# A change to a kernel

A Trainium2 kernel in Tile. Each change is traced through the code before it is run; then its result is given, and at the end why.

## The inputs

From the reference program:

~~~python
D_MODEL = 1024
BATCH = 1
SEQ = 1024
DEPTH = 1
N_MIXERS = 2
FNET_GROUPS = 8
FNET_GROUP_DIM = D_MODEL // FNET_GROUPS
DIFF_HEADS = 8
DK = D_MODEL // (2 * DIFF_HEADS)
DV = 2 * DK
QK_WIDTH = DIFF_HEADS * 2 * DK
V_WIDTH = DIFF_HEADS * DV
Q_BLOCK = 128
ALIBI_MAX_BIAS = 8.0
D_FF = 2816
CONV_WIDTH = 3
LN_EPS = 1e-5
ALPHA = (2.0 * DEPTH) ** 0.25
BETA = (8.0 * DEPTH) ** -0.25
kernel_name = "hybrid_fnet_diffattn_encoder"
_drawn_inputs = setup_inputs
def setup_inputs(seed: int = 0) -> dict:
    key = jax.random.key(seed)
    keys = iter(jax.random.split(key, 64))
    def nrm(shape, scale):
        return jax.random.normal(next(keys), shape, jnp.float32) * scale
    def gain(n):
        return 1.0 + nrm((n,), 0.02)
    d = {}
    d["x"] = nrm((BATCH, SEQ, D_MODEL), 1.0)
    d["c"] = nrm((BATCH, D_MODEL), 1.0)
    def ada(prefix):
        d[prefix + "ada_w"] = nrm((D_MODEL, 6 * D_MODEL), 0.5 * D_MODEL ** -0.5)
        d[prefix + "ada_b"] = nrm((6 * D_MODEL,), 0.01)
    def ln(name):
        d[name + "_g"] = gain(D_MODEL)
        d[name + "_b"] = nrm((D_MODEL,), 0.01)
    def ffn(prefix):
        d[prefix + "ffn_w_up"] = nrm((D_MODEL, 2 * D_FF), BETA * D_MODEL ** -0.5)
        d[prefix + "ffn_conv_w"] = nrm((CONV_WIDTH, 2 * D_FF), CONV_WIDTH ** -0.5)
        d[prefix + "ffn_conv_b"] = nrm((2 * D_FF,), 0.01)
        d[prefix + "ffn_w_down"] = nrm((D_FF, D_MODEL), BETA * D_FF ** -0.5)
    ada("l0_")
    d["l0_fnet_w_out"] = nrm((D_MODEL, D_MODEL), BETA * D_MODEL ** -0.5)
    ln("l0_ln_mix")
    ffn("l0_")
    ln("l0_ln_ffn")
    ada("l1_")
    w_qk = nrm((D_MODEL, 2 * QK_WIDTH), D_MODEL ** -0.5)
    w_v = nrm((D_MODEL, V_WIDTH), BETA * D_MODEL ** -0.5)
    d["l1_attn_w_in"] = jnp.concatenate([w_qk, w_v], axis=1)
    d["l1_attn_lambda_q1"] = nrm((DK,), 0.1)
    d["l1_attn_lambda_k1"] = nrm((DK,), 0.1)
    d["l1_attn_lambda_q2"] = nrm((DK,), 0.1)
    d["l1_attn_lambda_k2"] = nrm((DK,), 0.1)
    d["l1_attn_subln_g"] = gain(DV)
    d["l1_attn_w_out"] = nrm((V_WIDTH, D_MODEL), BETA * V_WIDTH ** -0.5)
    ln("l1_ln_mix")
    ffn("l1_")
    ln("l1_ln_ffn")
    return d
def setup_inputs(seed=0):
    import zlib
    import numpy as np
    out = dict(_drawn_inputs(seed))
    spreads = {}
    factors = {'l0_ada_b': 8.0,
     'l0_ln_mix_g': 7.338,
     'l0_ln_mix_b': 14.852,
     'l0_ffn_conv_b': 64.0,
     'l0_ln_ffn_g': 8.004,
     'l0_ln_ffn_b': 16.336,
     'l0_ffn_w_up': 3.813,
     'l0_ffn_conv_w': 3.782,
     'l0_ffn_w_down': 3.751}
    for name, (base, spread) in spreads.items():
        noise = np.random.default_rng([zlib.crc32(name.encode()), seed]).standard_normal(out[name].shape)
        drawn = base * np.exp(spread * noise) if base else spread * noise
        out[name] = __import__('jax').numpy.asarray(drawn.astype(out[name].dtype))
    for name, factor in factors.items():
        out[name] = (out[name] * factor).astype(out[name].dtype)
    return out
~~~

## The kernel

This version passes the check below.

~~~python
import math
from contextlib import ExitStack
import concourse.bass as bass
import concourse.tile as tile
from concourse import mybir
from concourse._compat import with_exitstack
F32 = mybir.dt.float32
F32R = mybir.dt.float32r
AF = mybir.ActivationFunctionType
ALU = mybir.AluOpType
MS = bass.MemoryType
S = 1024
D = 1024
F = 2816
NB = F // 128
KT = D // 128
ALPHA = 2.0 ** 0.25
EPS = 1e-5
HALF_DC = 0.5 * S / math.sqrt(S * 128.0)
IN_NAMES = (
    "x", "xm", "c", "ada_w", "ada_b", "ada_b2", "w_ab", "w_ny", "mix_g", "mix_b", "w_up", "cw",
    "w_down", "ffn_g", "ffn_b", "dft_seq", "dft_ch", "ny_ch", "ny_mask", "ident",
)
@with_exitstack
def encoder_layer(ctx: ExitStack, tc: tile.TileContext, I, out: bass.AP):
    nc = tc.nc
    act, dve, pool, pe, sp = nc.scalar, nc.vector, nc.gpsimd, nc.tensor, nc.sync
    cp = ctx.enter_context(tc.tile_pool(name="cp", bufs=1))
    sm = ctx.enter_context(tc.tile_pool(name="sm", bufs=6))
    big = ctx.enter_context(tc.tile_pool(name="big", bufs=1))
    dram = ctx.enter_context(tc.tile_pool(name="dram", bufs=1, space=MS.DRAM))
    def slot(i, shape, dt, name):
        return big.tile([128] + list(shape), dt, tag=f"s{i}", name=name)
    x1d = dram.tile([S, D], F32, name="x1d")
    gd = dram.tile([NB, 128, S], F32, name="gd")
    def split(hi, lo, src):
        act.activation(hi, src, AF.Copy)
        dve.tensor_tensor(lo, src, hi, ALU.subtract)
    mhalf = cp.tile([128, 1], F32, name="mhalf")
    pool.memset(mhalf, -0.5)
    ccol = cp.tile([128, KT], F32, name="ccol")
    sp.dma_start(ccol, I["c"])
    pairs = ((0, 4), (2, 6), (1, 5), (3, 7))
    xt = [None] * 8
    for pr in pairs:
        for t in pr[::-1]:
            xt[t] = slot(t, [D], F32, f"x{t}")
            sp.dma_start(xt[t], I["x"][128 * t : 128 * t + 128, :])
    stage_c1 = []
    for i in range(3):
        r = slot(36 + i, [2, 512], F32, f"c1raw{i}")
        sp.dma_start(r, I["dft_seq"][i])
        stage_c1.append(r)
    sel = cp.tile([128, 4, 128], F32, tag="sel", name="sel")
    pool.memset(sel, 0.0)
    for i in range(4):
        pool.memset(sel[32 * i : 32 * i + 1, i, :], 1.0)
    ca = cp.tile([128, KT], F32, name="ca")
    act.activation(ca, ccol, AF.Silu)
    cb = cp.tile([128, KT, 32], F32, name="cb")
    dve.tensor_copy(cb, ca.unsqueeze(2).broadcast_to([128, KT, 32]))
    psA = tc.tile_pool(name="psA", bufs=1, space=MS.PSUM)
    ps = psA.__enter__()
    def bank(i, name, shape=(512,)):
        return ps.tile([128] + list(shape), F32, tag=f"b{i}", name=name)
    mod_r, mod_c = {}, {}
    n_aw = [0]
    def ada_load(sec, part=0, parts=1):
        n = 1024 // parts
        abt = cp.tile([128, 256], F32, tag="abt", bufs=2, name=f"abt{sec}_{part}")
        sp.dma_start(abt[:, : n // 4], I["ada_b"][sec] if parts == 1 else I["ada_b2"][sec, part])
        ws = []
        c0 = 1024 * sec + n * part
        for i in range(KT // parts):
            w = slot((31, 32, 33, 34, 35, 47)[n_aw[0] % (6 if sec < 2 else 3)], [parts, n], F32, f"aw{sec}_{part}_{i}")
            n_aw[0] += 1
            rows = I["ada_w"][128 * parts * i : 128 * parts * (i + 1), c0 : c0 + n]
            sp.dma_start(w, rows.rearrange("(k p) n -> p k n", p=128))
            ws += [w[:, k, :] for k in range(parts)]
        return abt, ws, n // 4, f"{sec}_{part}"
    def ada_mm(sec, loaded, col=None, bk=7):
        abt, ws, q, nm = loaded
        pm = bank(bk, f"ada{nm}", (q,))
        for kt in range(KT):
            for g in range(4):
                pe.matmul(pm[32 * g : 32 * g + 32, :], cb[:, kt, :], ws[kt][:, q * g : q * g + q],
                          start=(kt == 0), stop=(kt == KT - 1), tile_position=(0, 32 * g))
        dve.tensor_tensor(abt[:, :q], pm, abt[:, :q], ALU.add)
        mod_r[sec] = abt
        if col is not None:
            nb_ = q // 128
            pt = bank(7, f"adat{nm}", (nb_, 128))
            for b in range(nb_):
                pe.transpose(pt[:, b, :], abt[:, 128 * b : 128 * b + 128], ident)
            dve.tensor_copy(col.rearrange("p (i b) -> p i b", b=nb_), pt.rearrange("p b (i r) -> p i b r", r=32)[:, :, :, 0])
    def row_bcast(sec, dst, get_bank):
        for h in range(2):
            pb = get_bank(f"bc{sec}_{h}")
            for q in range(2):
                pe.matmul(pb[:, 256 * q : 256 * q + 256], sel[:, 2 * h + q, :], mod_r[sec], start=True, stop=True)
            act.activation(dst[:, 512 * h : 512 * h + 512], pb, AF.Copy)
    SH1, SC1, G1, SH2, SC2, G2 = range(6)
    ident = cp.tile([128, 128], F32, name="ident")
    sp.dma_start(ident, I["ident"])
    sc1 = cp.tile([128, 8], F32, name="sc1")
    sc1r = cp.tile([128, 8], F32, name="sc1r")
    for part in range(2):
        cs = slice(4 * part, 4 * part + 4)
        ada_mm(SC1, ada_load(SC1, part, 2), sc1r[:, cs])
        dve.tensor_scalar(sc1[:, cs], sc1r[:, cs], 1.0, None, ALU.add)
    sh1 = cp.tile([128, 8], F32, name="sh1")
    dch = slot(45, [512], F32, "dch")
    sp.dma_start(dch, I["dft_ch"])
    nyr = slot(44, [8, 128], F32, "nyr")
    sp.dma_start(nyr, I["ny_ch"])
    nym = cp.tile([128, 8], F32, name="nym")
    sp.dma_start(nym, I["ny_mask"])
    ada_mm(SH1, ada_load(SH1), sh1)
    shpm = cp.tile([128, 8, 2], F32, name="shpm")
    for k, sgn in ((0, 1.0), (1, -1.0)):
        dve.tensor_scalar(shpm[:, :, k], sh1, sgn * HALF_DC, None, ALU.mult)
    bh = [slot(8 + 2 * t, [D], F32R, f"bh{t}") for t in range(4)]
    bl = [slot(9 + 2 * t, [D], F32R, f"bl{t}") for t in range(4)]
    eh = [[slot(16 + 4 * t + 2 * q, [D], F32R, f"eh{q}{t}") for t in range(2)] for q in range(2)]
    el = [[slot(17 + 4 * t + 2 * q, [D], F32R, f"el{q}{t}") for t in range(2)] for q in range(2)]
    n_f = [0]
    def fold_split(name, a, b, op, h, l, cs):
        v = slot(39 + n_f[0] % 5, [512], F32, f"f{name}_{cs.start}")
        n_f[0] += 1
        dve.tensor_tensor(v, a[:, cs], b[:, cs], op)
        split(h[:, cs], l[:, cs], v)
    for t, t4 in pairs:
        ve = sm.tile([128, 2], F32, tag="ve2", name=f"vea{t}")
        mu = sm.tile([128, 2], F32, tag="mu2", name=f"mua{t}")
        if t in (0, 2):
            junk = slot(46, [D], F32, f"junk{t}")
            su = sm.tile([128, 2], F32, tag="su2", name=f"sua{t}")
            act.activation(junk, xt[t4], AF.Copy, accum_out=su[:, 0:1])
            dve.tensor_scalar(mu[:, 1:2], su[:, 0:1], -1.0 / D, None, ALU.mult)
            act.activation(junk, xt[t4], AF.Square, bias=mu[:, 1:2], accum_out=su[:, 1:2])
            dve.tensor_scalar(ve[:, 1:2], su[:, 1:2], 1.0 / D, EPS, ALU.mult, ALU.add)
            todo = ((0, t),)
        else:
            todo = ((1, t4), (0, t))
        for i, tt in todo:
            st = sm.tile([128, 2, 6], F32, tag="st", name=f"sta{tt}")
            for q in range(2):
                dve.bn_stats(st[:, q, :], xt[tt][:, 512 * q : 512 * q + 512])
            mv = sm.tile([128, 2], F32, tag="mv", name=f"mva{tt}")
            dve.bn_aggr(mv, st)
            dve.tensor_scalar(ve[:, i : i + 1], mv[:, 1:2], EPS, None, ALU.add)
            dve.tensor_scalar(mu[:, i : i + 1], mv[:, 0:1], -1.0, None, ALU.mult)
        rs = sm.tile([128, 2], F32, tag="rs2", name=f"rsa{t}")
        pool.tensor_tensor(rs, ve, mhalf.broadcast_to([128, 2]), ALU.pow)
        nb = sm.tile([128, 2], F32, tag="nb2", name=f"nba{t}")
        dve.tensor_tensor(nb, mu, rs, ALU.mult)
        act.activation(xt[t4], xt[t4], AF.Identity, scale=rs[:, 1:2], bias=nb[:, 1:2])
        if t == 3:
            dve.tensor_scalar(xt[t], xt[t], rs[:, 0:1], nb[:, 0:1], ALU.mult, ALU.add)
        else:
            act.activation(xt[t], xt[t], AF.Identity, scale=rs[:, 0:1], bias=nb[:, 0:1])
    c1h, c1l = [], []
    for i in range(3):
        h = slot(25 + 2 * i, [2, 512], F32R, f"c1h{i}")
        l = slot(26 + 2 * i, [2, 512], F32R, f"c1l{i}")
        split(h, l, stage_c1[i])
        c1h.append(h)
        c1l.append(l)
    dch_hl = slot(24, [2, 512], F32R, "dch_hl")
    dch_h, dch_l = dch_hl[:, 0], dch_hl[:, 1]
    nyt = slot(48, [8, 128], F32R, "nyt")
    for c0 in (0, 512):
        cs = slice(c0, c0 + 512)
        for t, t4 in pairs:
            fold_split(f"b{t}", xt[t], xt[t4], ALU.subtract, bh[t], bl[t], cs)
        for t, t4 in pairs:
            dve.tensor_tensor(xt[t][:, cs], xt[t][:, cs], xt[t4][:, cs], ALU.add)
        for p in (0, 1):
            for q, op in ((0, ALU.add), (1, ALU.subtract)):
                fold_split(f"e{q}{p}", xt[p], xt[p + 2], op, eh[q][p], el[q][p], cs)
    split(dch_h, dch_l, dch)
    act.activation(nyt, nyr, AF.Copy)
    w_raw = {}
    w_slots = ((35, 46), (47, 6), (25, 26), (27, 28))
    e_slots = (45, 34, 30, 46)
    def w_load(gp):
        a = slot(w_slots[gp][0], [D], F32, f"wa{gp}")
        b = slot(w_slots[gp][1], [D], F32, f"wb{gp}")
        sp.dma_start(a, I["w_ab"][0, :, gp, :])
        sp.dma_start(b, I["w_ab"][1, :, gp, :])
        w_raw[gp] = (a, b)
    g1 = slot(7, [D], F32, "g1")
    ada_mm(G1, ada_load(G1))
    row_bcast(G1, g1, lambda n: bank(7, n))
    w_load(0)
    w_load(1)
    P_t, Q_t = [None] * 4, [None] * 4
    zn = cp.tile([128, 128], F32R, name="zn")
    pool.memset(zn.bitcast(F32), 0.0)
    dcs = cp.tile([128, 8, 2], F32, name="dcs")
    u5 = cp.tile([128, 2, 8], F32R, name="u5")
    pN = bank(6, "pN")
    n_o = [0]
    def hl3(ps_ap, hi_l, lo_l, hi_r, lo_r, first, last):
        pe.matmul(ps_ap, hi_l, hi_r, start=first, stop=False)
        pe.matmul(ps_ap, hi_l, lo_r, start=False, stop=False)
        pe.matmul(ps_ap, lo_l, hi_r, start=False, stop=last)
    def obank(name):
        n_o[0] += 1
        return bank(n_o[0] % 4, name)
    def mm_odd(c):
        cs = slice(128 * c, 128 * c + 128)
        po = obank(f"po{c}")
        for i, t in enumerate((0, 2, 1, 3)):
            hl3(po, bh[t][:, cs], bl[t][:, cs], c1h[t // 2][:, t % 2, :], c1l[t // 2][:, t % 2, :], i == 0, i == 3)
        return po
    def mm_even(c):
        cs = slice(128 * c, 128 * c + 128)
        pv = obank(f"pe{c}")
        for q in range(2):
            fs = slice(256 * q, 256 * q + 256)
            for t in range(2):
                hl3(pv[:, fs], eh[q][t][:, cs], el[q][t][:, cs], c1h[2][:, t, fs], c1l[2][:, t, fs], t == 0, t == 1)
        return pv
    def odd(u):
        return u.rearrange("p (h i r) -> p h i r", h=2, r=2)[:, :, :, 1]
    def even(u):
        return u.rearrange("p (h i r) -> p r h i", h=2, r=4)[:, 0:4:2]
    uv = {}
    LOOK = 1
    pos_ = {c: mm_odd(c) for c in range(LOOK)}
    for c in range(8):
        pv = mm_even(c)
        po = pos_.pop(c)
        uh = slot(2 * (c % 3), [1024], F32R, f"uh{c}")
        ul = slot(2 * (c % 3) + 1, [1024], F32R, f"ul{c}")
        po_v = po.rearrange("p (h i) -> p h i", h=2)
        pv_v = pv.rearrange("p (q h i) -> p q h i", q=2, h=2)
        sc = sc1[:, c : c + 1]
        act.activation(odd(uh), po_v, AF.Identity, scale=sc)
        dve.scalar_tensor_tensor(odd(ul), po_v, sc, odd(uh), ALU.mult, ALU.subtract)
        for q in range(2):
            act.activation(even(uh)[:, q], pv_v[:, q], AF.Identity, scale=sc)
            dve.scalar_tensor_tensor(even(ul)[:, q], pv_v[:, q], sc, even(uh)[:, q], ALU.mult, ALU.subtract)
        dve.scalar_tensor_tensor(dcs[:, c, :], pv[:, 0:256:128], sc, shpm[:, c, :], ALU.mult, ALU.add)
        dve.tensor_copy(uh[:, 0:1], dcs[:, c, 0:1])
        dve.tensor_tensor(ul[:, 0:1], dcs[:, c, 0:1], uh[:, 0:1], ALU.subtract)
        uv[c] = (uh, ul)
        if c + LOOK < 8:
            pos_[c + LOOK] = mm_odd(c + LOOK)
        for k, u in enumerate((uh, ul)):
            pe.matmul(pN, nyt[:, c, :], u[:, 0:512], start=(c == 0 and k == 0), stop=(c == 7 and k == 1))
        if c % 2 == 0:
            continue
        gp = c // 2
        pp = bank(4, f"pp{gp}")
        pq = bank(5, f"pq{gp}")
        for dst, base, rng in ((pp, 0, slice(0, 512)), (pq, 256, slice(512, 1024))):
            for e in range(2):
                uh, ul = uv[2 * gp + e]
                ls = slice(base + 128 * e, base + 128 * e + 128)
                hl3(dst, dch_h[:, ls], dch_l[:, ls], uh[:, rng], ul[:, rng], e == 0, e == 1)
        P_t[gp] = slot(36 + gp, [2, 512], F32R, f"P{gp}")
        Q_t[gp] = slot(40 + gp, [2, 512], F32R, f"Q{gp}")
        split(P_t[gp][:, 0, :], P_t[gp][:, 1, :], pp)
        pool.memset(Q_t[gp][:, :, 0:1].bitcast(F32), 0.0)
        split(Q_t[gp][:, 0, 1:512], Q_t[gp][:, 1, 1:512], pq[:, 1:512])
    w_load(2)
    w_load(3)
    alt = cp.tile([128, 128], F32R, name="alt")
    act.activation(alt, nyt[:, 0, 0:1].broadcast_to([128, 128]), AF.Copy)
    W = {}
    for gp in range(4):
        a, b = w_raw[gp]
        e = slot(e_slots[gp], [D], F32, f"we{gp}")
        pool.tensor_tensor(e, a, b, ALU.add)
        pool.tensor_tensor(a, a, b, ALU.subtract)
        for k, w in ((0, e), (1, a)):
            pool.tensor_tensor(w, w, g1, ALU.mult)
            h = slot(8 + 4 * gp + 2 * k, [D], F32R, f"wh{gp}_{k}")
            l = slot(9 + 4 * gp + 2 * k, [D], F32R, f"wl{gp}_{k}")
            split(h, l, w)
            W[gp, k] = (h, l)
    zt = slot(34, [2, 4, 128], F32R, "zt")
    pool.memset(zt.bitcast(F32), 0.0)
    split(u5[:, 0, :], u5[:, 1, :], dcs[:, :, 1])
    p5 = bank(4, "p5", (4,))
    for e in range(2):
        ls = slice(128 * e, 128 * e + 128)
        hl3(p5, dch_h[:, ls], dch_l[:, ls], u5[:, 0, e::2], u5[:, 1, e::2], e == 0, e == 1)
    split(zt[:, 0, :, 0], zt[:, 1, :, 0], p5)
    p8 = bank(5, "p8", (8,))
    for k in range(2):
        pe.matmul(p8, alt, u5[:, k, :], start=(k == 0), stop=(k == 1))
    n5 = cp.tile([128, 1], F32, name="n5")
    n5j = cp.tile([128, 8], F32, name="n5j")
    dve.scalar_tensor_tensor(n5j, p8, 1.0, nym, ALU.mult, ALU.mult, accum_out=n5)
    nyk = slot(44, [512], F32R, "nyk")
    for dst, src in ((nyk, pN), (zn[:, 0:1], n5)):
        act.activation(dst, src, AF.Copy)
        dve.tensor_tensor(dst[64:72], src[64:72], dst[64:72], ALU.subtract)
    wr = slot(6, [D], F32, "wnr")
    sp.dma_start(wr, I["w_ny"])
    dve.tensor_tensor(wr, wr, g1, ALU.mult)
    wn = slot(24, [D], F32R, "wn")
    act.activation(wn, wr, AF.Copy)
    dve.tensor_tensor(wn[32:40], wr[32:40], wn[32:40], ALU.subtract)
    sh2 = cp.tile([128, 8], F32, name="sh2")
    ada_mm(SH2, ada_load(SH2), sh2)
    sc2 = cp.tile([128, 8], F32, name="sc2")
    sc2r = cp.tile([128, 8], F32, name="sc2r")
    ada_mm(SC2, ada_load(SC2), sc2r)
    dve.tensor_scalar(sc2, sc2r, 1.0, None, ALU.add)
    mixg = slot(47, [D], F32, "mixg")
    sp.dma_start(mixg, I["mix_g"])
    mixb = slot(46, [D], F32, "mixb")
    sp.dma_start(mixb, I["mix_b"])
    h2t = [slot(k, [S], F32, f"h2t{k}") for k in range(KT)]
    def inv_std(ss, name):
        ve = sm.tile([128, 1], F32, tag="ve", name=f"ve_{name}")
        dve.tensor_scalar(ve, ss, 1.0 / D, EPS, ALU.mult, ALU.add)
        rs = sm.tile([128, 1], F32, tag="rs", name=f"rs_{name}")
        pool.tensor_tensor(rs, ve, mhalf, ALU.pow)
        return rs
    for n_t, t in enumerate((1, 2, 3, 0)):
        ts_ = slice(128 * t, 128 * t + 128)
        xr = []
        for m, src in ((0, I["x"]), (1, I["xm"])):
            v = slot(25 + (2 * n_t + m) % 3, [D], F32, f"xr{t}_{m}")
            sp.dma_start(v, src[ts_, :])
            xr.append(v)
        if n_t == 2:
            l_g2 = ada_load(G2)
        s_ = [slot(28 + (2 * n_t + m) % 3, [D], F32, f"s{t}_{m}") for m in range(2)]
        sums = [sm.tile([128, 2], F32, tag=f"sum{m}", name=f"sum{t}_{m}") for m in range(2)]
        for h in range(2):
            hs = slice(512 * h, 512 * h + 512)
            pa = bank((4 * n_t + 2 * h) % 6, f"A{t}_{h}")
            pb = bank((4 * n_t + 2 * h + 1) % 6, f"B{t}_{h}")
            for gp in range(4):
                hl3(pa, P_t[gp][:, 0, ts_], P_t[gp][:, 1, ts_], W[gp, 0][0][:, hs], W[gp, 0][1][:, hs], gp == 0, False)
            pe.matmul(pa, nyk[:, ts_], wn[:, hs], start=False, stop=True)
            for gp in range(4):
                hl3(pb, Q_t[gp][:, 0, ts_], Q_t[gp][:, 1, ts_], W[gp, 1][0][:, hs], W[gp, 1][1][:, hs],
                    gp == 0, gp == 3 and t > 0)
            if t == 0:
                for gp in range(4):
                    hl3(pb, zt[:, 0, gp, :], zt[:, 1, gp, :], W[gp, 0][0][:, hs], W[gp, 0][1][:, hs], False, False)
                pe.matmul(pb, zn, wn[:, hs], start=False, stop=True)
            for m in range(2):
                dve.scalar_tensor_tensor(xr[m][:, hs], xr[m][:, hs], ALPHA, pa, ALU.mult, ALU.add)
                dve.scalar_tensor_tensor(s_[m][:, hs], pb, (-1.0, 1.0)[m], xr[m][:, hs], ALU.mult, ALU.add,
                                         accum_out=sums[m][:, h : h + 1])
        if n_t == 3:
            ada_mm(G2, l_g2, bk=4)
        for m in range(2):
            nm = f"m{t}_{m}"
            x1 = s_[m]
            nmu = sm.tile([128, 1], F32, tag="nmu", name=f"nmu{nm}")
            dve.tensor_scalar(nmu, sums[m][:, 0:1], sums[m][:, 1:2], -1.0 / D, ALU.add, ALU.mult)
            ss = sm.tile([128, 1], F32, tag="ss", name=f"ss{nm}")
            act.activation(xr[m], x1, AF.Square, bias=nmu, accum_out=ss)
            rs = inv_std(ss, nm)
            dve.scalar_tensor_tensor(x1, x1, nmu, mixg, ALU.add, ALU.mult)
            sx = sm.tile([128, 1], F32, tag="sx", name=f"sx{nm}")
            dve.scalar_tensor_tensor(x1, x1, rs, mixb, ALU.mult, ALU.add, accum_out=sx)
            pool.dma_start(x1d[512 * m + 128 * t : 512 * m + 128 * t + 128, :], x1)
            nmu2 = sm.tile([128, 1], F32, tag="nmu2", name=f"nmv{nm}")
            dve.tensor_scalar(nmu2, sx, -1.0 / D, None, ALU.mult)
            hh = slot((35, 48)[m], [D], F32, f"h{nm}")
            ss2 = sm.tile([128, 1], F32, tag="ss2", name=f"st{nm}")
            act.activation(hh, x1, AF.Square, bias=nmu2, accum_out=ss2)
            rs2 = inv_std(ss2, "h" + nm)
            nb = sm.tile([128, 1], F32, tag="nb", name=f"nb{nm}")
            dve.tensor_tensor(nb, nmu2, rs2, ALU.mult)
            act.activation(hh, x1, AF.Identity, scale=rs2, bias=nb)
            for q in range(2):
                pt = bank(6 + q, f"tr{nm}_{q}", (4, 128))
                for b in range(4):
                    k = 4 * q + b
                    pe.transpose(pt[:, b, :], hh[:, 128 * k : 128 * k + 128], ident)
                for b in range(4):
                    k = 4 * q + b
                    if m == 0:
                        parts = [(h2t[k][:, ts_], pt[:, b, :])]
                    elif t == 0:
                        parts = [(h2t[k][:, 512:513], pt[:, b, 0:1]), (h2t[k][:, 897:1024][:, ::-1], pt[:, b, 1:128])]
                    else:
                        parts = [(h2t[k][:, 897 - 128 * t : 1025 - 128 * t][:, ::-1], pt[:, b, :])]
                    for dst, src in parts:
                        if b % 2:
                            act.activation(dst, src, AF.Identity, scale=sc2[:, k : k + 1], bias=sh2[:, k : k + 1])
                        else:
                            dve.tensor_scalar(dst, src, sc2[:, k : k + 1], sh2[:, k : k + 1], ALU.mult, ALU.add)
    T_slots = list(range(8, 24)) + list(range(36, 44)) + [24, 44, 25, 26]
    B = {(kh, ph): [h2t[4 * kh + q][:, 512 * ph : 512 * ph + 512] for q in range(4)] for kh in range(2) for ph in range(2)}
    ops = {}
    def t_op(name, n, pieces):
        hi, lo = [], []
        for i in range(2):
            h = slot(T_slots[4 * n + 2 * i], [2, 512], F32R, f"T{name}h{i}")
            l = slot(T_slots[4 * n + 2 * i + 1], [2, 512], F32R, f"T{name}l{i}")
            for q in range(2):
                split(h[:, q, :], l[:, q, :], pieces[2 * i + q])
                hi.append(h[:, q, :])
                lo.append(l[:, q, :])
        ops[name] = (hi, lo)
    def comb(name, x, y, op, sl):
        out_ = []
        for i in range(2):
            v = slot(sl + i, [2, 512], F32, f"{name}_{i}")
            for q in range(2):
                pool.tensor_tensor(v[:, q, :], x[2 * i + q], y[2 * i + q], op)
                out_.append(v[:, q, :])
        return out_
    cw = cp.tile([128, NB, 2, 4], F32, name="cw")
    sp.dma_start(cw, I["cw"])
    raws = {}
    def up_load(j):
        sl = (45, 27) if j == 0 else ((29, 30) if j % 2 else (27, 28))
        raws[j] = []
        for q in range(2):
            r = slot(sl[q], [4, 256], F32, f"wu{j}_{q}")
            sp.dma_start(r, I["w_up"][j, q])
            raws[j].append(r)
    up_load(0)
    up_load(1)
    raw0 = raws[0]
    a0 = {}
    for n, (kh, v) in enumerate(((0, 0), (0, 1), (1, 0), (1, 1))):
        o = slot(T_slots[24 + n], [2, 4, 128], F32R, f"a0_{n}")
        split(o[:, 0], o[:, 1], raw0[kh][:, :, 128 * v : 128 * v + 128])
        a0[kh, v] = o
    t_op("B11", 0, B[0, 0])
    t_op("B21", 1, B[1, 0])
    t_op("B12", 5, B[0, 1])
    t_op("B22", 2, B[1, 1])
    psA.__exit__(None, None, None)
    psb = ctx.enter_context(tc.tile_pool(name="psB", bufs=8, space=MS.PSUM))
    def gated(j, u_v, u_g):
        tv = []
        for v, u in ((0, u_v), (1, u_g)):
            tt = slot(3 + (2 * j + v) % 3, [S], F32, f"t{j}_{v}")
            w = cw[:, j, v, :]
            act.activation(tt, u, AF.Identity, scale=w[:, 1:2], bias=w[:, 3:4])
            dve.scalar_tensor_tensor(tt[:, 1:S], u[:, 0 : S - 1], w[:, 0:1], tt[:, 1:S], ALU.mult, ALU.add)
            dve.scalar_tensor_tensor(tt[:, 0 : S - 1], u[:, 1:S], w[:, 2:3], tt[:, 0 : S - 1], ALU.mult, ALU.add)
            tv.append(tt)
        act.activation(tv[1], tv[1], AF.Gelu)
        gg = u_g
        dve.tensor_tensor(gg[:, 0:513], tv[0][:, 0:513], tv[1][:, 0:513], ALU.mult)
        dve.tensor_tensor(gg[:, 513:1024][:, ::-1], tv[0][:, 513:1024], tv[1][:, 513:1024], ALU.mult)
        pool.dma_start(gd[j], gg)
    u0 = []
    acc0 = {}
    for ph in range(2):
        for v in range(2):
            acc = psb.tile([128, 512], F32, tag="x", name=f"x0_{ph}{v}")
            for kh in range(2):
                o = a0[kh, v]
                th, tl = ops[("B11", "B12", "B21", "B22")[2 * kh + ph]]
                for kt in range(4):
                    hl3(acc, o[:, 0, kt, :], o[:, 1, kt, :], th[kt], tl[kt], kh == 0 and kt == 0, kh == 1 and kt == 3)
            acc0[ph, v] = acc
    T1 = comb("T1", B[0, 1], B[0, 0], ALU.subtract, 31)
    T2 = comb("T2", B[1, 1], T1, ALU.subtract, 33)
    t_op("T2", 4, T2)
    t_op("T1", 3, T1)
    T3 = comb("T3", B[1, 1], B[0, 1], ALU.subtract, 31)
    T4 = comb("T4", T2, B[1, 0], ALU.subtract, 46)
    t_op("T3", 5, T3)
    t_op("T4", 6, T4)
    for v in range(2):
        u = slot(v, [S], F32, f"u0_{v}")
        for ph in range(2):
            act.activation(u[:, 512 * ph : 512 * ph + 512], acc0[ph, v], AF.Copy)
        u0.append(u)
    gated(0, u0[0], u0[1])
    A_slots = [33, 34, 35, 45, 46, 47, 48]
    for j in range(1, NB):
        if j > 1:
            up_load(j)
        raw = raws[j]
        A11, A21 = raw[0][:, :, 0:128], raw[0][:, :, 128:256]
        A12, A22 = raw[1][:, :, 0:128], raw[1][:, :, 128:256]
        S12 = slot(31, [2, 4, 128], F32, f"S12_{j}")
        S34 = slot(32, [2, 4, 128], F32, f"S34_{j}")
        S1, S2, S3, S4 = S12[:, 0], S12[:, 1], S34[:, 0], S34[:, 1]
        pool.tensor_tensor(S1, A21, A22, ALU.add)
        pool.tensor_tensor(S2, S1, A11, ALU.subtract)
        pool.tensor_tensor(S3, A11, A21, ALU.subtract)
        pool.tensor_tensor(S4, A12, S2, ALU.subtract)
        def product(n, a, tname):
            o = slot(A_slots[n], [2, 4, 128], F32R, f"a{j}_{n}")
            split(o[:, 0], o[:, 1], a)
            acc = psb.tile([128, 512], F32, tag="x", name=f"x{j}_{n}")
            th, tl = ops[tname]
            for kt in range(4):
                hl3(acc, o[:, 0, kt, :], o[:, 1, kt, :], th[kt], tl[kt], kt == 0, kt == 3)
            return acc
        if j == NB - 1:
            g2 = slot(27, [D], F32, "g2")
            row_bcast(G2, g2, lambda n: psb.tile([128, 512], F32, tag="x", name=n))
        p12 = slot(6, [2, 512], F32, f"p12_{j}")
        u34 = slot(7, [2, 512], F32, f"u34_{j}")
        p1, u2, u3, u4 = p12[:, 0], p12[:, 1], u34[:, 0], u34[:, 1]
        uv_ = slot((2 * j) % 3, [S], F32, f"uv{j}")
        ug_ = slot((2 * j + 1) % 3, [S], F32, f"ug{j}")
        x = product(0, A11, "B11")
        act.activation(p1, x, AF.Copy)
        x = product(1, S2, "T2")
        dve.tensor_tensor(u2, x, p1, ALU.add)
        x5 = product(2, S1, "T1")
        dve.tensor_tensor(u4, x5, u2, ALU.add)
        x = product(3, A12, "B21")
        dve.tensor_tensor(uv_[:, 0:512], x, p1, ALU.add)
        x = product(4, S3, "T3")
        dve.tensor_tensor(u3, x, u2, ALU.add)
        dve.tensor_tensor(ug_[:, 512:], x5, u3, ALU.add)
        x = product(5, S4, "B22")
        dve.tensor_tensor(uv_[:, 512:], x, u4, ALU.add)
        x = product(6, A22, "T4")
        dve.tensor_tensor(ug_[:, 0:512], u3, x, ALU.subtract)
        gated(j, uv_, ug_)
    NK = NB // 2
    PAIRS = [(k, min(2, NK - k)) for k in range(0, NK, 2)]
    NP = len(PAIRS)
    T_n = [T_slots[4 * n : 4 * n + 4] for n in range(7)]
    bq = {
        (0, 0): T_n[0] + T_n[4][:2],
        (1, 0): T_n[4][2:] + T_n[3],
        (0, 1): T_n[1] + T_n[5][:2],
        (1, 1): T_n[5][2:] + T_n[2],
    }
    Bq = {}
    n_g = [0]
    raw_g, Sg = {}, {}
    def w_load(kh, nh, i, slots=None):
        k, n = PAIRS[i]
        w = slot((slots or bq[kh, nh])[i], [n, 512], F32, f"wd{kh}{nh}_{k}{'r' if slots else ''}")
        r0 = 128 * (NK * kh + k)
        sp.dma_start(w, I["w_down"][r0 : r0 + 128 * n, 512 * nh : 512 * nh + 512].rearrange("(k p) n -> p k n", p=128))
        Bq[kh, nh, i] = w
    def g_load(mh, kh, i, dst=None):
        k, n = PAIRS[i]
        n_g[0] += dst is None
        g = dst if dst is not None else slot((33, 34, 47, 48)[n_g[0] % 4 - 1], [n, 512], F32, f"gr{n_g[0]}")
        k0 = NK * kh + k
        sp.dma_start(g, gd[k0 : k0 + n, :, 512 * mh : 512 * mh + 512].rearrange("k p c -> p k c"))
        return g
    def sub(eng, d, x, y):
        eng.tensor_tensor(d, x, y, ALU.subtract)
        return d
    def load(p, i):
        if p == 1:
            w_load(0, 0, i)
            raw_g[p, i] = g_load(0, 0, i)
        elif p == 2:
            w_load(1, 0, i)
            raw_g[p, i] = g_load(0, 1, i)
        elif p == 5:
            w_load(0, 1, i)
            Sg[i] = slot(bq[1, 0][i], [PAIRS[i][1], 512], F32, f"Sg{i}")
            g_load(1, 0, i, Sg[i])
            raw_g[p, i] = g_load(1, 1, i)
        elif p == 6:
            w_load(1, 1, i)
            raw_g[p, i] = g_load(0, 0, i)
        elif p == 7:
            raw_g[p, i] = (g_load(0, 0, i), g_load(1, 0, i, slot(bq[1, 0][i], [PAIRS[i][1], 512], F32, f"gA21_{i}")))
        elif p == 3:
            raw_g[p, i] = g_load(0, 1, i)
        else:
            w_load(1, 0, i, bq[1, 1])
            raw_g[p, i] = g_load(1, 1, i, slot(bq[1, 0][i], [PAIRS[i][1], 512], F32, f"gA22_{i}"))
    def comb(p, i):
        r = raw_g.pop((p, i))
        B = {(kh, nh): Bq.get((kh, nh, i)) for kh in range(2) for nh in range(2)}
        we = dve if i % 2 else pool
        if p == 1:
            return r, B[0, 0]
        if p == 2:
            return r, B[1, 0]
        if p == 5:
            pool.tensor_tensor(Sg[i], Sg[i], r, ALU.add)
            return Sg[i], sub(we, B[0, 1], B[0, 1], B[0, 0])
        if p == 6:
            return sub(pool, Sg[i], Sg[i], r), sub(we, B[0, 1], B[1, 1], B[0, 1])
        if p == 7:
            return sub(pool, r[0], r[0], r[1]), sub(we, B[0, 0], B[0, 1], B[0, 0])
        if p == 3:
            return sub(pool, r, r, Sg[i]), B[1, 1]
        return r, sub(pool, B[1, 0], B[0, 1], B[1, 0])
    fin = bq[0, 0] + bq[0, 1]
    def operands(p, i, ab):
        res = []
        for side in range(2):
            hs, ls = (((28, 31), (32, 35)), ((45, 46), (29, 30)))[side]
            h_s, l_s = hs[i % 2], ls[i % 2]
            if p == 4:
                if i in (0, 1, 2, 5):
                    h_s, l_s = fin[2 * (i % 5) + side], fin[6 + 2 * (i % 5) + side]
            h = slot(h_s, [PAIRS[i][1], 512], F32R, f"d{p}_{side}h{i}")
            l = slot(l_s, [PAIRS[i][1], 512], F32R, f"d{p}_{side}l{i}")
            split(h, l, ab[side])
            res += [h, l]
        return res
    L, R = slice(0, 512), slice(512, 1024)
    C = [[slot(c, [D], F32, f"C{hf}_{m}") for m, c in enumerate(sl)] for hf, sl in enumerate(((0, 1, 4, 5), (2, 6, 7, 3)))]
    xr = {}
    def x_load(half, m):
        xr[half, m] = slot((24, 44)[m % 2], [D], F32, f"xf{half}_{m}")
        r0 = 512 * half + 128 * m
        sp.dma_start(xr[half, m], x1d[r0 : r0 + 128, :])
    def store(half, m):
        r0 = 512 * half + 128 * m
        (pool, sp)[half].dma_start(out[r0 : r0 + 128, :], C[half][m])
    def evac(p, m, x):
        c0, c1 = C[0][m], C[1][m]
        nm = f"f{p}{m}"
        if p == 1:
            act.activation(c1[:, L], x, AF.Copy)
        elif p == 2:
            dve.tensor_tensor(c0[:, L], x, c1[:, L], ALU.add)
        elif p == 5:
            act.activation(c1[:, R], x, AF.Copy)
        elif p == 6:
            dve.tensor_tensor(c1[:, L], x, c1[:, L], ALU.add)
            dve.tensor_tensor(c1[:, R], c1[:, R], c1[:, L], ALU.add)
        elif p == 3:
            dve.tensor_tensor(c0[:, R], x, c1[:, R], ALU.add)
        elif p == 7:
            dve.tensor_tensor(c1[:, R], x, c1[:, R], ALU.add)
            dve.tensor_tensor(c1[:, L], x, c1[:, L], ALU.add)
        elif m < 3:
            t = slot((33, 34)[m % 2], [512], F32, f"pg{m}")
            dve.tensor_tensor(t, x, g2[:, L], ALU.mult)
            dve.scalar_tensor_tensor(c1[:, L], t, -1.0, c1[:, L], ALU.mult, ALU.add, accum_out=st1[m][:, 0:1])
            nmu = sm.tile([128, 1], F32, tag="nmu", name=f"nmu{nm}")
            dve.tensor_scalar(nmu, st1[m][:, 0:1], st1[m][:, 1:2], -1.0 / D, ALU.add, ALU.mult)
            normed(1, m, nmu)
        else:
            t = slot((33, 34)[m % 2], [512], F32, f"pg{m}")
            dve.tensor_tensor(t, x, g2[:, L], ALU.mult)
            dve.tensor_tensor(c1[:, L], c1[:, L], t, ALU.subtract)
            dve.bn_stats(st1[m][:, 0, :], c1[:, L])
            mv = sm.tile([128, 2], F32, tag="mv", name=f"mv{nm}")
            dve.bn_aggr(mv, st1[m])
            ve = sm.tile([128, 1], F32, tag="ve", name=f"ve{nm}")
            dve.tensor_scalar(ve, mv[:, 1:2], EPS, None, ALU.add)
            rs = sm.tile([128, 1], F32, tag="rs", name=f"rs{nm}")
            pool.tensor_tensor(rs, ve, mhalf, ALU.pow)
            dve.scalar_tensor_tensor(c1, c1, mv[:, 0:1], ffg, ALU.subtract, ALU.mult)
            dve.scalar_tensor_tensor(c1, c1, rs, ffb, ALU.mult, ALU.add)
            store(1, m)
    def upper(m):
        c0, nm = C[0][m], f"fu{m}"
        sx = sm.tile([128, 1], F32, tag="sx", name=f"sx{nm}")
        pool.tensor_tensor(c0, c0, g2, ALU.mult)
        dve.scalar_tensor_tensor(c0, xr[0, m], ALPHA, c0, ALU.mult, ALU.add, accum_out=sx)
        nmu = sm.tile([128, 1], F32, tag="nmu", name=f"nmu{nm}")
        dve.tensor_scalar(nmu, sx, -1.0 / D, None, ALU.mult)
        normed(0, m, nmu)
    def normed(half, m, nmu):
        c, nm = C[half][m], f"fn{half}{m}"
        ss = sm.tile([128, 1], F32, tag="ss", name=f"ss{nm}")
        junk = cp.tile([128, D], mybir.dt.bfloat16, tag="sel", name=f"junk{nm}")
        act.activation(junk, c, AF.Square, bias=nmu, accum_out=ss)
        rs = inv_std(ss, nm)
        nb = sm.tile([128, 1], F32, tag="nb", name=f"nb{nm}")
        dve.tensor_tensor(nb, nmu, rs, ALU.mult)
        act.activation(c, c, AF.Identity, scale=rs, bias=nb)
        pool.tensor_tensor(c, c, ffg, ALU.mult)
        dve.tensor_tensor(c, c, ffb, ALU.add)
        store(half, m)
    st1 = []
    def lower(m):
        c1 = C[1][m]
        pool.tensor_tensor(c1, c1, g2, ALU.mult)
        dve.scalar_tensor_tensor(c1[:, L], xr[1, m][:, L], ALPHA, c1[:, L], ALU.mult, ALU.add)
        if m < 3:
            st = sm.tile([128, 2], F32, tag="sum0", name=f"stl{m}")
            dve.scalar_tensor_tensor(c1[:, R], xr[1, m][:, R], ALPHA, c1[:, R], ALU.mult, ALU.add, accum_out=st[:, 1:2])
        else:
            st = sm.tile([128, 2, 6], F32, tag="st", name=f"stl{m}")
            dve.scalar_tensor_tensor(c1[:, R], xr[1, m][:, R], ALPHA, c1[:, R], ALU.mult, ALU.add)
            dve.bn_stats(st[:, 1, :], c1[:, R])
        st1.append(st)
    order = (1, 2, 5, 6, 3, 7, 4)
    steps = [(p, i) for p in order for i in range(NP)]
    ready, opnd, loaded, prepared, split_n = {}, {}, 0, 0, 0
    TAIL = {3: 2, 7: 2, 4: 4}
    acc, late = None, []
    XL = {(3, 3): (0, 0), (3, 4): (0, 1), (7, 2): (0, 2), (7, 3): (0, 3), (7, 4): (1, 0), (7, 5): (1, 1), (4, 1): (1, 2), (4, 2): (1, 3)}
    ctx.enter_context(tc.manual_schedule(engines={mybir.EngineType.SP}))
    for n, (p, i) in enumerate(steps):
        while loaded < min(len(steps), n + 7):
            load(*steps[loaded])
            loaded += 1
        while prepared < min(len(steps), n + 3):
            ready[steps[prepared]] = comb(*steps[prepared])
            prepared += 1
        if (p, i) in XL:
            x_load(*XL[p, i])
        if i == 0:
            acc = [psb.tile([128, 512], F32, tag="x", name=f"o{p}_{m}") for m in range(4)]
            late = []
        if (p, i) == (3, 0):
            ffg = slot(25, [D], F32, "ffg")
            sp.dma_start(ffg, I["ffn_g"])
            ffb = slot(26, [D], F32, "ffb")
            sp.dma_start(ffb, I["ffn_b"])
        if p == 4 and 1 <= i <= 4:
            lower(i - 1)
        while split_n < min(len(steps), n + 1):
            opnd[steps[split_n]] = operands(*steps[split_n], ready.pop(steps[split_n]))
            split_n += 1
        late.append((PAIRS[i], opnd.pop((p, i))))
        if p == 7 and 1 <= i <= 4:
            upper(i - 1)
        tail = TAIL.get(p, 0)
        if i < NP - max(tail, 1):
            todo, final = [late.pop()], False
        elif i == NP - 1:
            todo, final = late, True
        else:
            continue
        for m in range(4):
            ms = slice(128 * m, 128 * m + 128)
            for (k, kn), (gh, gl, wh, wl) in todo:
                for q in range(kn):
                    hl3(acc[m], gh[:, q, ms], gl[:, q, ms], wh[:, q, :], wl[:, q, :], k + q == 0, k + q == NK - 1)
            if final:
                evac(p, m, acc[m])
def _constants():
    import numpy as np
    scale = 1.0 / math.sqrt(S * 128.0)
    n = np.arange(S // 2)[:, None]
    def cs(k, f):
        return f(2.0 * np.pi * ((n * k[None, :]) % S) / S) * scale
    k1 = np.arange(1, 512, 2)
    odd = np.concatenate([cs(k1, np.cos), cs(k1, np.sin)], 1)
    k0 = np.arange(0, 512, 4)
    c0 = cs(k0, np.cos)
    alt = ((-1.0) ** n[:, 0]) * scale
    dc = 0.5 * (scale + alt)
    ny = 0.5 * (alt - scale)
    c0[:, 0] = dc
    s0 = cs(k0, np.sin)
    s0[:, 0] = ny
    k2 = np.arange(2, 512, 4)
    even = np.concatenate([c0, s0, cs(k2, np.cos), cs(k2, np.sin)], 1)[:256]
    dft_odd = odd.reshape(4, 128, 512).transpose(1, 0, 2)
    dft_even = even.reshape(2, 128, 512).transpose(1, 0, 2)
    d = np.arange(128)[:, None]
    j = np.arange(64)[None, :]
    ang = 2.0 * np.pi * ((d * j) % 128) / 128.0
    ch = np.zeros((128, 2, 2, 128))
    for e in range(2):
        ch[:, 0, e, 64 * e : 64 * e + 64] = np.cos(ang)
        ch[:, 1, e, 64 * e : 64 * e + 64] = np.sin(ang)
    nyc = np.zeros((128, 8, 128))
    for g in range(8):
        for r in (0, 32, 64):
            nyc[:, g, r + g] = (-1.0) ** np.arange(128)
    nym = np.zeros((128, 8))
    for g in range(8):
        nym[[g, 32 + g, 64 + g], g] = 1.0
    f = np.float32
    seq = np.stack([dft_odd[:, 0:2], dft_odd[:, 2:4], dft_even])
    return {
        "dft_seq": np.ascontiguousarray(seq, f),
        "dft_ch": np.ascontiguousarray(ch.reshape(128, 512), f),
        "ny_ch": np.ascontiguousarray(nyc, f),
        "ny_mask": np.ascontiguousarray(nym, f),
        "ident": np.eye(128, dtype=f),
    }
def _order():
    return list(range(513)) + list(range(1023, 512, -1))
def arrange(i):
    import numpy as np
    def rows(v):
        return np.ascontiguousarray(np.broadcast_to(v, (128, v.shape[0])))
    x = i["x"][0]
    wo = i["l0_fnet_w_out"].reshape(8, 128, D)
    wa = wo[:, 0:64]
    wb = np.zeros_like(wa)
    wb[:, 1:] = wo[:, :64:-1]
    w_ab = np.stack([w.reshape(4, 128, D).transpose(1, 0, 2) for w in (wa, wb)])
    w_ny = np.zeros((128, D), wo.dtype)
    for r in (0, 32, 64):
        w_ny[r : r + 8] = wo[:, 64]
    wu = i["l0_ffn_w_up"].reshape(2, 4, 128, 2, NB, 128)
    cw = np.concatenate([i["l0_ffn_conv_w"], i["l0_ffn_conv_b"][None]], 0).reshape(4, 2, NB, 128)
    a = {
        "x": x,
        "xm": x[_order()[512:]],
        "c": i["c"].reshape(KT, 128).T,
        "ada_w": i["l0_ada_w"],
        "ada_b": np.repeat(i["l0_ada_b"].reshape(6, 4, 256), 32, axis=1),
        "ada_b2": np.repeat(i["l0_ada_b"].reshape(6, 2, 4, 128), 32, axis=2),
        "w_ab": w_ab,
        "w_ny": w_ny,
        "mix_g": rows(i["l0_ln_mix_g"]),
        "mix_b": rows(i["l0_ln_mix_b"]),
        "w_up": wu.transpose(4, 0, 2, 1, 3, 5).reshape(NB, 2, 128, 4, 256),
        "cw": cw.transpose(3, 2, 1, 0),
        "w_down": i["l0_ffn_w_down"],
        "ffn_g": rows(i["l0_ln_ffn_g"]),
        "ffn_b": rows(i["l0_ln_ffn_b"]),
    }
    a.update(_constants())
    return {k: np.ascontiguousarray(a[k]) for k in IN_NAMES}
def kernel(**inputs):
    import numpy as _np
    import concourse.bacc as _bacc
    import concourse.tile as _tile
    from concourse.bass_utils import run_bass_kernel_spmd as _run
    arrays = arrange({k: _np.asarray(v) for k, v in inputs.items()})
    nc = _bacc.Bacc("TRN2", target_bir_lowering=False, num_devices=1)
    aps = {
        k: nc.dram_tensor(f"in_{k}_dram", a.shape, mybir.dt.from_np(a.dtype), kind="ExternalInput").ap()
        for k, a in arrays.items()
    }
    out = nc.dram_tensor("out_0_dram", (S, D), F32, kind="ExternalOutput").ap()
    with _tile.TileContext(nc, schedule_with_timeline_sim=True) as tc:
        encoder_layer(tc, aps, out)
    r = _run(nc, [{f"in_{k}_dram": a for k, a in arrays.items()}], core_ids=[0])
    return r.results[0]["out_0_dram"][_order()].reshape(1, S, D)
~~~

## The check

Each version is built for the chip and then run in the instruction-level simulator with its race detector on. The run must end, and the outputs must be finite and agree with the reference within bounds. A version can fail by a data race, a semaphore race, a deadlock, NaN or inf, wrong values, a read of memory that it has not written, or a refusal by the build. The simulator fills memory that was never written with NaN and refuses most reads of bytes that still belong to an earlier tile. Tile gives a tile its slot at its first write; tiles of one tag take their slots in the order in which the code first writes them, while other ready work may be reordered; a deadlock over slots is found when the kernel is built.

## Change 1, to the kernel above

~~~diff
--- before.py
+++ after.py
@@ -59,11 +59,14 @@
     act.activation(ca, ccol, AF.Silu)
     cb = cp.tile([128, KT, 32], F32, name="cb")
     dve.tensor_copy(cb, ca.unsqueeze(2).broadcast_to([128, KT, 32]))
-    psA = tc.tile_pool(name="psA", bufs=1, space=MS.PSUM)
-    ps = psA.__enter__()
+    ps = ctx.enter_context(tc.tile_pool(name="ps", bufs=1, space=MS.PSUM))
     def bank(i, name, shape=(512,)):
         return ps.tile([128] + list(shape), F32, tag=f"b{i}", name=name)
-    mod_r, mod_c = {}, {}
+    n_x = [0]
+    def xbank(name):
+        n_x[0] += 1
+        return bank(n_x[0] % 8, name)
+    mod_r = {}
     n_aw = [0]
     def ada_load(sec, part=0, parts=1):
         n = 1024 // parts
@@ -322,7 +325,7 @@
         rs = sm.tile([128, 1], F32, tag="rs", name=f"rs_{name}")
         pool.tensor_tensor(rs, ve, mhalf, ALU.pow)
         return rs
-    for n_t, t in enumerate((1, 2, 3, 0)):
+    for n_t, t in enumerate((1, 2, 0, 3)):
         ts_ = slice(128 * t, 128 * t + 128)
         xr = []
         for m, src in ((0, I["x"]), (1, I["xm"])):
@@ -394,12 +397,20 @@
                             dve.tensor_scalar(dst, src, sc2[:, k : k + 1], sh2[:, k : k + 1], ALU.mult, ALU.add)
     T_slots = list(range(8, 24)) + list(range(36, 44)) + [24, 44, 25, 26]
     B = {(kh, ph): [h2t[4 * kh + q][:, 512 * ph : 512 * ph + 512] for q in range(4)] for kh in range(2) for ph in range(2)}
+    GRP = (slice(0, 384), slice(642, 1024), slice(384, 642))
+    Hh = [slot(T_slots[2 * k], [S], F32R, f"Hh{k}") for k in range(KT)]
+    Hl = [slot(T_slots[2 * k + 1], [S], F32R, f"Hl{k}") for k in range(KT)]
     ops = {}
+    def quarter(kh, ph):
+        r = slice(512 * ph, 512 * ph + 512)
+        return [Hh[4 * kh + q][:, r] for q in range(4)], [Hl[4 * kh + q][:, r] for q in range(4)]
+    for kh in range(2):
+        ops[f"B{kh + 1}1"], ops[f"B{kh + 1}2"] = quarter(kh, 0), quarter(kh, 1)
     def t_op(name, n, pieces):
         hi, lo = [], []
         for i in range(2):
-            h = slot(T_slots[4 * n + 2 * i], [2, 512], F32R, f"T{name}h{i}")
-            l = slot(T_slots[4 * n + 2 * i + 1], [2, 512], F32R, f"T{name}l{i}")
+            h = slot(T_slots[16 + 4 * n + 2 * i], [2, 512], F32R, f"T{name}h{i}")
+            l = slot(T_slots[17 + 4 * n + 2 * i], [2, 512], F32R, f"T{name}l{i}")
             for q in range(2):
                 split(h[:, q, :], l[:, q, :], pieces[2 * i + q])
                 hi.append(h[:, q, :])
@@ -427,16 +438,11 @@
     up_load(1)
     raw0 = raws[0]
     a0 = {}
+    A0_slots = (45, 31, 32, 33)
     for n, (kh, v) in enumerate(((0, 0), (0, 1), (1, 0), (1, 1))):
-        o = slot(T_slots[24 + n], [2, 4, 128], F32R, f"a0_{n}")
+        o = slot(A0_slots[n], [2, 4, 128], F32R, f"a0_{n}")
         split(o[:, 0], o[:, 1], raw0[kh][:, :, 128 * v : 128 * v + 128])
         a0[kh, v] = o
-    t_op("B11", 0, B[0, 0])
-    t_op("B21", 1, B[1, 0])
-    t_op("B12", 5, B[0, 1])
-    t_op("B22", 2, B[1, 1])
-    psA.__exit__(None, None, None)
-    psb = ctx.enter_context(tc.tile_pool(name="psB", bufs=8, space=MS.PSUM))
     def gated(j, u_v, u_g):
         tv = []
         for v, u in ((0, u_v), (1, u_g)):
@@ -451,30 +457,26 @@
         dve.tensor_tensor(gg[:, 0:513], tv[0][:, 0:513], tv[1][:, 0:513], ALU.mult)
         dve.tensor_tensor(gg[:, 513:1024][:, ::-1], tv[0][:, 513:1024], tv[1][:, 513:1024], ALU.mult)
         pool.dma_start(gd[j], gg)
-    u0 = []
-    acc0 = {}
-    for ph in range(2):
+    u0 = [slot(v, [S], F32, f"u0_{v}") for v in range(2)]
+    for gi, g in enumerate(GRP):
+        for k in range(KT):
+            split(Hh[k][:, g], Hl[k][:, g], h2t[k][:, g])
         for v in range(2):
-            acc = psb.tile([128, 512], F32, tag="x", name=f"x0_{ph}{v}")
-            for kh in range(2):
-                o = a0[kh, v]
-                th, tl = ops[("B11", "B12", "B21", "B22")[2 * kh + ph]]
-                for kt in range(4):
-                    hl3(acc, o[:, 0, kt, :], o[:, 1, kt, :], th[kt], tl[kt], kh == 0 and kt == 0, kh == 1 and kt == 3)
-            acc0[ph, v] = acc
-    T1 = comb("T1", B[0, 1], B[0, 0], ALU.subtract, 31)
-    T2 = comb("T2", B[1, 1], T1, ALU.subtract, 33)
-    t_op("T2", 4, T2)
-    t_op("T1", 3, T1)
-    T3 = comb("T3", B[1, 1], B[0, 1], ALU.subtract, 31)
-    T4 = comb("T4", T2, B[1, 0], ALU.subtract, 46)
-    t_op("T3", 5, T3)
-    t_op("T4", 6, T4)
-    for v in range(2):
-        u = slot(v, [S], F32, f"u0_{v}")
-        for ph in range(2):
-            act.activation(u[:, 512 * ph : 512 * ph + 512], acc0[ph, v], AF.Copy)
-        u0.append(u)
+            acc = bank((4, 5, 0, 1, 2, 3)[2 * gi + v], f"x0_{gi}{v}", (g.stop - g.start,))
+            for k in range(KT):
+                o = a0[k // 4, v]
+                hl3(acc, o[:, 0, k % 4, :], o[:, 1, k % 4, :], Hh[k][:, g], Hl[k][:, g], k == 0, k == KT - 1)
+            act.activation(u0[v][:, g], acc, AF.Copy)
+    T1 = comb("T1", B[0, 1], B[0, 0], ALU.subtract, 34)
+    T2 = comb("T2", B[1, 1], T1, ALU.subtract, 46)
+    t_op("T2", 1, T2)
+    t_op("T1", 0, T1)
+    T3 = comb("T3", B[1, 1], B[0, 1], ALU.subtract, 34)
+    T4 = comb("T4", T2, B[1, 0], ALU.subtract, 32)
+    ops["T3"] = ops["B12"]
+    for q in range(4):
+        split(ops["T3"][0][q], ops["T3"][1][q], T3[q])
+    t_op("T4", 2, T4)
     gated(0, u0[0], u0[1])
     A_slots = [33, 34, 35, 45, 46, 47, 48]
     for j in range(1, NB):
@@ -493,14 +495,14 @@
         def product(n, a, tname):
             o = slot(A_slots[n], [2, 4, 128], F32R, f"a{j}_{n}")
             split(o[:, 0], o[:, 1], a)
-            acc = psb.tile([128, 512], F32, tag="x", name=f"x{j}_{n}")
+            acc = xbank(f"x{j}_{n}")
             th, tl = ops[tname]
             for kt in range(4):
                 hl3(acc, o[:, 0, kt, :], o[:, 1, kt, :], th[kt], tl[kt], kt == 0, kt == 3)
             return acc
         if j == NB - 1:
             g2 = slot(27, [D], F32, "g2")
-            row_bcast(G2, g2, lambda n: psb.tile([128, 512], F32, tag="x", name=n))
+            row_bcast(G2, g2, xbank)
         p12 = slot(6, [2, 512], F32, f"p12_{j}")
         u34 = slot(7, [2, 512], F32, f"u34_{j}")
         p1, u2, u3, u4 = p12[:, 0], p12[:, 1], u34[:, 0], u34[:, 1]
@@ -525,13 +527,8 @@
     NK = NB // 2
     PAIRS = [(k, min(2, NK - k)) for k in range(0, NK, 2)]
     NP = len(PAIRS)
-    T_n = [T_slots[4 * n : 4 * n + 4] for n in range(7)]
-    bq = {
-        (0, 0): T_n[0] + T_n[4][:2],
-        (1, 0): T_n[4][2:] + T_n[3],
-        (0, 1): T_n[1] + T_n[5][:2],
-        (1, 1): T_n[5][2:] + T_n[2],
-    }
+    late = T_slots[20:24] + T_slots[16:20] + T_slots[:16]
+    bq = {kn: late[6 * n : 6 * n + 6] for n, kn in enumerate(((0, 0), (1, 0), (0, 1), (1, 1)))}
     Bq = {}
     n_g = [0]
     raw_g, Sg = {}, {}
@@ -703,7 +700,7 @@
         if (p, i) in XL:
             x_load(*XL[p, i])
         if i == 0:
-            acc = [psb.tile([128, 512], F32, tag="x", name=f"o{p}_{m}") for m in range(4)]
+            acc = [xbank(f"o{p}_{m}") for m in range(4)]
             late = []
         if (p, i) == (3, 0):
             ffg = slot(25, [D], F32, "ffg")
~~~

### Trace

**Step 1, the hunks in order.**
- Pool `psA` is replaced by `ps`, kept open to the end, with tags b0..b7 and bufs=1. `xbank` rotates b1..b7,b0. `mod_c` is dropped.
- The mix loop order becomes (1,2,0,3).
- `GRP` is three column ranges. `Hh[k]`, `Hl[k]` go in `T_slots[2k]`, `T_slots[2k+1]`. `quarter` supplies B11, B12, B21, B22. `t_op` now indexes from 16.
- `A0_slots` = (45,31,32,33) holds the four `a0` tiles. The B `t_op` calls, the psA exit and `psB` are removed.
- The j = 0 block runs per group with banks 4,5,0,1,2,3. `u0` (slots 0,1) is written per group. T1 goes to 34, T2 to 46, T3 to 34, T4 to 32. T3's operands overwrite B12's.
- `product`, `row_bcast(G2)` and the down-projection `acc` take `xbank`.
- `bq` is rebuilt from `late`.

**Step 2, PSUM.** Eight tags, each padded to one bank, make 16 KiB per partition, exactly PSUM. No second PSUM pool remains, because every `psb.tile` is replaced: the x0 accumulators, `product`, the G2 broadcast and `acc`. In the j loop the longest-held accumulator is `x5`, taken at product 2 and last read after product 4. Two further banks are taken in between, out of eight. Each down product holds four banks and the next takes the other four. No reuse here needs a bank before its readers are listed.

**Step 3, mix order.** For n_t = 2, t = 0, the banks are 8%6 = 2,3 and then 4,5. For n_t = 3, t = 3, they are 0,1 and 2,3. `ada_mm(G2, l_g2, bk=4)` takes b4 after B/A of n_t = 2 have been read. For t = 0, `gp == 3 and t > 0` is false, so the `zt` and `zn` matmuls close the group with stop=True. Each t is visited once, so x1d and h2t are still covered.

**Step 4, groups.** Do the ranges tile 1024? They are 384 + 382 + 258 = 1024. After t = 1,2,0 the m = 0 side has columns 0:384. The m = 1 side has 769:897, 641:769, 512 and 897:1024. Group 0 and group 1 (642:1024) are therefore ready before t = 3. Column 641, 384:512 and 513:641 fall in group 2. Each accumulator has at most 384 fp32, under one bank. Every column of Hh and Hl is written before a product reads it.

**Step 5, Hh and Hl slots.** They land in slots 8..23, which held `wh`/`wl` with last readers in the mix loop. t_op("T2",1) uses T_slots[20..23] = 40..43 (Q tiles). t_op("T1",0) uses 36..39 (P tiles). t_op("T4",2) uses 24,44,25,26, which are wn, nyk and xr. All of these are finished in code by then. T3 overwrites `quarter(0,1)`. No product in the j loop names "B12", and group 1 and 2 matmuls precede the overwrite as ordinary tracked reads.

**Step 6, u0 in slots 0 and 1.** `act.activation(u0[v][:, g], acc, AF.Copy)` at gi = 0 is the first write of slot 0, which holds h2t[0]. Later code still reads h2t[0]: the group 1 and 2 splits, T1 and T3. Is that a cycle? Those reads need Hh/Hl, slots 34/35/46/47 and earlier tiles, none of which waits for u0. The banks of the six accumulators differ as well. The readers are ready work that can move ahead of the copy, so this delays u0 without tying a knot.

**Step 7, A0_slots against the raw weights.** `up_load` is outside every hunk and still reads:
`sl = (45, 27) if j == 0 else (...)`
So `raws[0][0]` is the tile "wu0_0" in tag s45, filled by `sp.dma_start(r, I["w_up"][j, q])`. `raws[0][1]` is in s27. The `big` pool has bufs=1.

The a0 loop at n = 0 has kh = 0, v = 0:
`o = slot(A0_slots[n], [2, 4, 128], F32R, f"a0_{n}")` gives tag s45.
`split(o[:, 0], o[:, 1], raw0[kh][:, :, 128 * v : 128 * v + 128])` then runs:
`act.activation(hi, src, AF.Copy)` with hi in a0_0 and src in wu0_0.

Both tiles belong to the one slot of s45. The first write of a0_0 needs wu0_0 released. The release of wu0_0 depends on all its accessors, and this same activation is one of them. `dve.tensor_tensor(lo, src, hi, ...)` reads wu0_0 too, and it needs `hi` written first. At n = 1 (slot 31) `raw0[0]` is read again for v = 1.

**Step 8, can any order avoid it?** The activation both requires the slot and holds the old tile alive, so reordering other work does not help. Placing a0_0 before wu0_0 is excluded, because first writes follow code order and a0_0's data comes from wu0_0. The former slot, T_slots[24] = 24, was distinct from 45, so the old version had no such overlap. n = 1,2,3 use 31,32,33 with sources in 45 and 27. Those slots last held G2's ada weights, read by `ada_mm` at n_t = 3, so they free up normally.

**Step 9, T combs.** T1 in 34,35 follows zt and hh; T2 in 46,47 follows mixb and mixg; T3 in 34,35 follows T1, read by T2 and t_op T1. T4 in 32,33 follows a0_2 and a0_3, read by the group matmuls. These chains have an end, apart from their shared reliance on a0.

**Step 10, bq.** `late` is 40..43, 36..39, 8..23, 24 entries. This gives (0,0) = 40..43,36,37; (1,0) = 38,39,8..11; (0,1) = 12..17; (1,1) = 18..23. They are disjoint. The later `late = []` comes after `bq` is built.

**Step 11, weighing.** The only fault found is the s45 self-wait, and it is certain on every schedule. It concerns slot assignment, so it should be met while the kernel is being built, before any value is computed. The forecast is a deadlock: a0_0 waits for wu0_0 to be released, and wu0_0 waits for the instruction that writes a0_0.

Verdict before the run: it deadlocks (chance of passing: 3 in 100).

### Result

The version deadlocked.

~~~text
DeadlockException: Deadlock detected!
Tile a0_0_1882 (needed by I-1883, InstActivation from kernel.py::37) is waiting for a slot of tag 's45' of pool 'big' (bufs=1); all of that tag's slots are held by wu0_0_1874.
Tile wu3_1_2470 (needed by I-2471, InstDMACopy from kernel.py::435) is waiting for a slot of tag 's30' of pool 'big' (bufs=1); all of that tag's slots are held by wu1_1_1880.
Tile wu4_1_2616 (needed by I-2617, InstDMACopy from kernel.py::435) is waiting for a slot of tag 's28' of pool 'big' (bufs=1); all of that tag's slots are held by wu2_1_2324.
Tile wu4_0_2614 (needed by I-2615, InstDMACopy from kernel.py::435) is waiting for a slot of tag 's27' of pool 'big' (bufs=1); all of that tag's slots are held by wu2_0_2322.
Tile wu3_0_2468 (needed by I-2469, InstDMACopy from kernel.py::435) is waiting for a slot of tag 's29' of pool 'big' (bufs=1); all of that tag's slots are held by wu1_0_1878.
Tile wd00_0_5261 (needed by I-5262, InstDMACopy from kernel.py::539) is waiting for a slot of tag 's40' of pool 'big' (bufs=1); all of that tag's slots are held by TT2h0_2112.
Tile a2_6_2439 (needed by I-2440, InstActivation from kernel.py::37) is waiting for a slot of tag 's48' of pool 'big' (bufs=1); all of that tag's slots are held by a1_6_2293.
Tile t0_1_2172 (needed by I-2173, InstActivation from kernel.py::451) is waiting for a slot of tag 's4' of pool 'big' (bufs=1); all of that tag's slots are held by h2t4_1150.
Tile T4_0_2142 (needed by I-2143, InstTensorTensor from kernel.py::424) is waiting for a slot of tag 's32' of pool 'big' (bufs=1); all of that tag's slots are held by a0_2_1888.
Tile S12_2_2326 (needed by I-2328, InstTensorTensor from kernel.py::491) is waiting for a slot of tag 's31' of pool 'big' (bufs=1); all of that tag's slots are held by S12_1_2180.
Tile a1_2_2224 (needed by I-2225, InstActivation from kernel.py::37) is waiting for a slot of tag 's35' of pool 'big' (bufs=1); all of that tag's slots are held by T3_1_2139.
[cut]
~~~

## Trying a fix

Step 7 found this fault: a0_0_1882 waits on I-1883, the activation in `split`, for tag s45 held by wu0_0_1874, its source. The later printed waits do not name this pair; the message is cut. Slot 28 separates them: it holds an `s_` tile before and wu2_1 afterwards.

~~~diff
--- before.py
+++ after.py
@@ -439,5 +439,5 @@
     raw0 = raws[0]
     a0 = {}
-    A0_slots = (45, 31, 32, 33)
+    A0_slots = (28, 31, 32, 33)
     for n, (kh, v) in enumerate(((0, 0), (0, 1), (1, 0), (1, 1))):
         o = slot(A0_slots[n], [2, 4, 128], F32R, f"a0_{n}")
~~~

Slot 28 last holds an `s_` tile of the final mix pass, whose readers need no a0 tile, and wu2_1 is first written after a0_0, whose last readers are the group matmuls. T4 in 32 and 33 waits on those matmuls too. The remaining risk is u0 in slots 0 and 1, written in code before the last h2t reads; the six group accumulators use distinct banks, so no cycle appears. Space is unchanged. Chance of passing: 86 in 100.

The patched version passed the check.

The run confirms the cause and bears out the forecast: with `a0_0` in slot 28 the build orders every instruction, and the check passes in the simulator, not on a chip. The patch cures the fault. The change keeps all its other lines. `a0_0` now waits for the last `s_` tile in slot 28, and `wu2_1` for the matmuls that read `a0_0`. The other three targets already avoid sources 45 and 27.

## Why change 1 failed

The rule that decides the case is that a tile takes its slot at its first write, as the check states, and that a slot of a one-buffer tag is freed only after every access of its holder, as the trace's release rule says. So a first write may not read the tile that it replaces. Before the change `T_slots[24 + n]` kept all four targets apart from both source slots.

On a chip. The build stops while the instructions are being ordered, so no program exists and nothing reaches a chip.

The trace in hindsight. Step 7 decided it, by reading the unchanged `up_load` against the new `A0_slots`; step 8 rightly found that no reordering helps. Step 9 had already tied the T4 chain to a0.

Step 6's view of `u0` is borne out: the patched version keeps `u0` in slots 0 and 1, still first written in code before the last reads of `h2t`, and it passed. The bank, column group and `bq` plans of steps 2, 4 and 10 were in that run as well.

To carry over. When a change reassigns fixed one-buffer tags, compare each new target tag with the tag of the tile that its first write reads, including allocations outside the diff. If the two tags are equal, the build deadlocks on that instruction. It deadlocks as well where any other access of the old tile has to wait for that first write, directly or through other tiles.
